# A change to a kernel

A Trainium2 kernel in raw Bass. Each change is traced through the code before it is run; then its result is given, and at the end why.

## The inputs

From the reference program:

~~~python
D_MODEL = 1024
BATCH = 1
SEQ = 256
DEPTH = 2
CHUNK = 64
Q_BLOCK = 128
NORM_EPS = 1e-6
DA_HEADS = 4
DA_DK = 64
DA_DV = 2 * DA_DK
HG_HEADS = 4
HG_DK = 128
HG_DV = 128
ML_HEADS = 4
ML_DK = 128
ML_DV = 128
ML_CONV = 4
N_BRANCH = 3
BRANCH_W = 512
D_FF = 2816
N_EXPERTS = 8
TOP_K = 2
N_DENSE = (DEPTH + 1) // 2
N_MOE = DEPTH // 2
A_QK = DA_HEADS * DA_DK
COLS = (('a_q1', A_QK), ('a_q2', A_QK), ('a_k1', A_QK), ('a_k2', A_QK),
        ('a_v', DA_HEADS * DA_DV),
        ('b_q', HG_HEADS * HG_DK), ('b_f', HG_HEADS * HG_DK),
        ('b_i', HG_HEADS * HG_DV), ('b_g', HG_HEADS * HG_DV),
        ('c_qk', 2 * ML_HEADS * ML_DK), ('c_v', ML_HEADS * ML_DV),
        ('c_o', ML_HEADS * ML_DV), ('c_i', ML_HEADS), ('c_f', ML_HEADS),
        ('gate', N_BRANCH * D_MODEL))
COL_NAMES = tuple(n for n, _ in COLS)
COL_OFFSETS = tuple(int(v) for v in np.cumsum([s for _, s in COLS])[:-1])
D_IN = sum(s for _, s in COLS)
HEAD_DIM = 64
BLOCK = 128
def setup_inputs(seed=0):
    out = dict(first_inputs(seed))
    for name, value in second_inputs(seed + 1).items():
        if name != "x":
            out[name + "_2"] = value
    return out
def setup_inputs(seed=0):
    import zlib
    import numpy as np
    out = dict(_drawn_inputs(seed))
    spreads = {}
    factors = {'norm1_w': 4.677,
     'norm2_w': 2.999,
     'c_conv_b': 6.889,
     'a_qnorm_w': 8.0,
     'a_knorm_w': 7.431,
     'a_lambda_q1': 4.753,
     'a_lambda_k1': 4.701,
     'a_lambda_q2': 5.926,
     'a_lambda_k2': 5.13,
     'a_subln_w': 8.0,
     'b_lb_logits': 3.675,
     'b_gnorm_w': 8.0,
     'c_igate_b': 64.0,
     'c_norm_w': 8.0,
     'moe_router_b': 6.972,
     'norm_g_2': 8.0,
     'fox_q_norm_2': 8.0,
     'fox_k_norm_2': 8.0,
     'dsw_q_norm_2': 8.0,
     'dsw_k_norm_2': 8.0}
    for name, (base, spread) in spreads.items():
        noise = np.random.default_rng([zlib.crc32(name.encode()), seed]).standard_normal(out[name].shape)
        drawn = base * np.exp(spread * noise) if base else spread * noise
        out[name] = __import__('jax').numpy.asarray(drawn.astype(out[name].dtype))
    for name, factor in factors.items():
        out[name] = (out[name] * factor).astype(out[name].dtype)
    return out
~~~

## The kernel

This version passes the check below. Parts that the changes do not touch are left out, as marked.

~~~python
import math
from contextlib import ExitStack, contextmanager
import numpy as np
import concourse.bass as bass
from concourse import mybir
F32 = mybir.dt.float32
I32 = mybir.dt.int32
ACT = mybir.ActivationFunctionType
ALU = mybir.AluOpType
X = mybir.AxisListType.X
P = 128
D = 1024
KC = D // P
T = 2
S = T * P
DEPTH = 2
UNIT = 2048
UC = UNIT // KC
RING = 11
RING_MIX = 7
D_FF = 2816
FG = D_FF // UC
NE = 8
EXPERT_UNITS = 3 * FG
EPS = 1e-6
NEG = -1e30
HEADS = 4
# ... lines 28 to 59 left out
def stream_plan():
    def mixer(l):
        first = [("mod", l, j) for j in range(8)] if l == 0 else []
        pairs = [(name, l, j + o) for j in range(8) for name, o in (("b", 0), ("part", 8))[:2 - l]]
# ... lines 64 to 74 left out
    before = mixer(0) + ffn("f", 0) + mixer(1)
    experts = [u for e in range(NE) for u in ffn("m", e)]
    after = [("fox", 0, j) for j in range(4 * QUADS)] + [("foxo", 0, j) for j in range(4)]
    after += [("dsw", 0, j) for j in range((3 * DG + 1) * QUADS)] + [("dswo", 0, j) for j in range(4)]
    return before, experts, after
def ring_plan():
    before, experts, after = stream_plan()
    experts = experts * 2
    fills, last, out = [0] * RING, [None] * RING, []
    at, freed = 0, {"part": 0, "": 0}
    for name, l, j in before + experts + after:
        in_ffn = name[:2] in ("w1", "w2", "w3") or (name == "part" and (l == 1 or j >= 20))
        n = RING if in_ffn else RING_MIX
        if out and n != kind:
            at = 0
        kind, s = n, at % n
# ... lines 91 to 97 left out
class Count:
    def __init__(self, sem):
        self.sem, self.n, self.turn = sem, 0, 0
    def more(self, n=1):
        self.n += n
        return self.sem, self.n + self.turn
    def at(self, n):
        return self.sem, n + self.turn
@contextmanager
def turns(eng, times, per):
    with eng.Fori(0, times) as i:
        start = {c: c.n for c in per}
        for c, n in per.items():
            c.turn = i * n
        yield i
        for c, n in per.items():
            assert c.n - start[c] == n, (c.sem, c.n - start[c], n)
            c.turn, c.n = 0, start[c] + n * times
def two_blocks(nc, stream, cols_d, rows_d, bgate_d, x_d, pos_d, out_d, stop=None):
# ... lines 117 to 125 left out
    with ctx:
        def sb(name, *shape, dt=F32):
            return ctx.enter_context(nc.sbuf_tensor(name, list(shape), dt))
        def sem(name):
            return ctx.enter_context(nc.semaphore(name))
# ... lines 131 to 133 left out
        hT = sb("hT", P, KC, S)
        RW = 2560
        RA = sb("RA", P, T, RW)
        RB = sb("RB", P, T, RW)
        YT = sb("YT", P, 3, HEADS, S)
        QT2 = sb("QT2", P, 3072)
        gates_row = sb("gates_row", P, 2, D)
        colt = sb("colt", P, N_COLS)
        rowt = sb("rowt", P, N_ROWS)
        ident = sb("ident", P, P)
        ones = sb("ones", P, P)
        tri = sb("tri", P, P)
        causal = sb("causal", P, S)
        causalT = sb("causalT", P, P)
        dist = sb("dist", P, S)
        lev = sb("lev", P, len(LEVELS), P)
        dmask = sb("dmask", P, DG, S)
        sel = sb("sel", HEADS, HEADS, P)
        cond = sb("cond", P, KC)
        modc_l = [sb(f"modc{l}", P, 48) for l in range(DEPTH)]
        A1_l = [sb(f"A1{l}", P, KC) for l in range(DEPTH)]
        A2_l = [sb(f"A2{l}", P, KC) for l in range(DEPTH)]
        junk = sb("junk", P, P)
        small = sb("small", P, 512)
        lamt = sb("lamt", P, 8)
        lbc = sb("lbc", P, 6, HEADS)
        qc66 = sb("qc66", P, 2)
        part_sum = sb("part_sum", P, 4 * UC)
        aT_sb = sb("aT_sb", P, 2, P)
        comb = sb("comb", P, T, NE)
        cosr = sb("cosr", P, T, ROT)
        sinr = sb("sinr", P, T, ROT)
        posi = sb("posi", P, T, dt=I32)
        idx = sb("idx", P, S, dt=I32)
# ... lines 168 to 173 stand in the diff
        meansq = small[:, 128:176]
        ssx = small[:, 448:450]
        ps = ctx.enter_context(nc.psum_tensor("ps", [P, 8, 512], F32))
        PART = [part_sum[:, :], QT2[:, 2048:3072]]
        gates_l = [gates_row[:, :, :], QT2[:, 0:2048].rearrange("p (a b) -> p a b", a=2)]
        psS = [ps[:, 4:6, :].rearrange("p a b -> p (a b)"), ps[:, 6:8, :].rearrange("p a b -> p (a b)")]
# ... lines 180 to 185 left out
        landed = [sem(f"landed{s}") for s in range(RING)]
        unit_done = sem("unit_done")
        burst_for_dve = sem("burst_for_dve")
        burst_for_act = sem("burst_for_act")
        dve_took = sem("dve_took")
        act_took = sem("act_took")
        dve_gave_pe = sem("dve_gave_pe")
        act_gave_pe = sem("act_gave_pe")
        dve_gave_act = sem("dve_gave_act")
        act_gave_dve = sem("act_gave_dve")
        dve_step = sem("dve_step")
        act_step = sem("act_step")
# ... lines 198 to 203 stand in the diff
        work_free = sem("work_free")
        out_ready = sem("out_ready")
        out_written = sem("out_written")
# ... lines 207 to 214 stand in the diff
            eng.wait_ge(s, v if turn is None else turn * gain[s] + v)
            return bank
        A_QT = W[:, 0:2048].rearrange("p (b s) -> p b s", b=8)
        A_SQ = W[:, 2048:3072]
        COND = W[:, 3072:4096].rearrange("p (k n) -> p k n", k=KC)
# ... lines 220 to 241 left out
        D_SQ = W[:, 7168:8192]
        F_QA = W[:, 0:1056].rearrange("p (t v d) -> p t v d", t=T, v=8)
        F_QT = [a.rearrange("p (v s) -> p v s", v=8) for a in (W[:, 1056:3104], QT2[:, 0:2048])]
        D_QT = [a.rearrange("p (v s) -> p v s", v=12) for a in (W[:, 0:3072], QT2[:, :])]
        OG = YT[:, :, :, :].rearrange("p b h s -> p (b h s)")[:, 0:T * D].rearrange("p (t d) -> p t d", t=T)
# ... lines 247 to 258 stand in the diff
        def want(stage):
            return stages.index(stage) <= last
        ATT = [(t, h) for t in range(T) for h in range(4)]
        block = ctx.enter_context(nc.Block())
        @block.tensor
        def _(pe):
            done = Count(unit_done)
            for_dve, for_act = Count(burst_for_dve), Count(burst_for_act)
            took = {"dve": Count(dve_took), "act": Count(act_took)}
            from_dve, from_act = Count(dve_gave_pe), Count(act_gave_pe)
            freed = {}
            state = {"unit": 0, "U": 0, "T": 0, "S": 0}
            def free(bank):
                if bank in freed:
                    c, n = freed[bank]
                    pe.wait_ge(*c.at(n))
            def taken_by(who, banks, key):
                c = took[who]
                c.more()
                for b in banks:
                    freed[b] = (c, c.n)
                ticket[key] = (who, c.n)
            def need(key):
                who, n = ticket[key]
                pe.wait_ge(*took[who].at(n))
            def next_bank(kind):
                banks = {"U": [0, 1], "T": [2, 3], "S": [4, 6]}[kind]
                b = banks[state[kind] % 2]
                state[kind] += 1
                free(b)
                if kind == "S":
                    free(b + 1)
                return b
            def landed_unit(turn=None, base_fill=None):
                u = state["unit"]
                state["unit"] += 1
                s, fill, _ = plan[u]
                if turn is None:
                    pe.wait_ge(landed[s], 16 * fill)
                else:
                    pe.wait_ge(landed[s], turn * (16 * 3) + 16 * fill)
# ... lines 300 to 302 left out
            def rows_unit(who, key, turn=None, tiles=T, lhs=None):
# ... lines 304 to 310 left out
                m.then_inc(unit_done, 1)
# ... lines 312 to 316 left out
            def finish(m, who, banks, key):
                c, sem_ = (for_dve, burst_for_dve) if who == "dve" else (for_act, burst_for_act)
                c.more()
                m.then_inc(sem_, 1)
                full[key] = (banks[0], sem_, c.n)
                taken_by(who, banks, key)
            def transposes(who, key, ins, width=P):
                b = next_bank("T")
                for i, a in enumerate(ins):
                    m = pe.transpose(ps[0:width, b, i * P:(i + 1) * P], a, ident[:, :])
                finish(m, who, [b], key)
            def norm_T(tag, src):
                for t in range(T):
                    pe.wait_ge(*from_dve.more())
# ... lines 331 to 349 left out
            def mod(l, units):
                for j in units:
# ... lines 352 to 356 left out
                    m.then_inc(unit_done, 1)
                    unit_full("dve", [b], ("mod", l, j))
            def diff_attention(l):
                QT = A_QT
                for t in range(T):
                    pe.wait_ge(*from_dve.more())
# ... lines 363 to 366 left out
                for t in range(T):
# ... lines 368 to 378 left out
                    for h in range(HEADS):
# ... lines 380 to 387 left out
                        pe.wait_ge(*from_dve.more())
# ... lines 389 to 398 left out
            def y_T(l, br):
                for t in range(T):
                    pe.wait_ge(*from_dve.more())
                    transposes("dve", ("yT", l, br, t), [(Y_A, Y_B, Y_C)[br][:, t, i, :] for i in range(4)])
            def hgrn(l):
# ... lines 404 to 412 left out
                for n in range(len(LEVELS) + 1):
# ... lines 414 to 417 left out
                    pe.wait_ge(*from_dve.more())
# ... lines 419 to 426 left out
                pe.wait_ge(*from_dve.more())
# ... lines 428 to 491 left out
            def merge(l, br):
                need(("yT", l, br, T - 1))
                for j in range(2):
# ... lines 495 to 500 left out
                    m.then_inc(unit_done, 1)
                    unit_full("dve", [b, b + 1], ("branch", l, br, j))
            def project(tag, src_ready):
                for t in range(T):
                    pe.wait_ge(*from_dve.more())
                    for g in range(2):
                        transposes("act", (tag, t, g), [src_ready(t, 4 * g + i) for i in range(4)])
                need((tag, T - 1, 1))
                for j in range(4):
                    rows_unit("dve", (tag + "o", j))
            def mixer(l):
                if l == 0:
                    pe.wait_ge(*from_dve.more())
                    mod(l, range(8))
                    pe.wait_ge(masks_made, 1)
                norm_T(f"n1{l}", RB)
# ... lines 517 to 522 left out
                mlstm(l)
                merge(l, 0)
                gates(l, range(8, 12))
                y_T(l, 2)
                merge(l, 1)
                merge(l, 2)
# ... lines 529 to 554 stand in the diff
                    s = landed_unit(turn)
                    need(("act", l, g))
                    for t in range(tiles):
                        for n in range(2):
                            if g == 0:
                                free(4 + 2 * t + n)
                            for k in range(2):
                                m = pe.matmul(ps[:, 4 + 2 * t + n, :], actT[:, g % 2, k, t * P:(t + 1) * P],
                                              ring[:, s, k * D + n * 512:k * D + n * 512 + 512],
                                              start=g == 0 and k == 0, stop=g == FG - 1 and k == 1)
                    m.then_inc(unit_done, 1)
                    done.more()
                    full["y", l] = (4, unit_done, done.n)
                def turn_rows(g):
                    need(("w3", l, g))
                    transposes("act", ("act", l, g), [hid[:, g % 2, t, k * P:(k + 1) * P]
                                                   for k in range(2) for t in range(tiles)])
                for g in range(FG):
                    rows_unit("act", ("w1", l, g), turn, tiles)
                    if g >= 1:
# ... lines 575 to 584 stand in the diff
                        for _ in FFN_PARTS[g - 1]:
                            skip_unit()
                        for part in parts_by[g]:
                            mod_spread(*part)
                turn_rows(FG - 1)
# ... lines 590 to 597 stand in the diff
                    swiglu(l)
                    return
                b = next_bank("T")
                for t in range(T):
                    for k in range(KC):
                        m = pe.matmul(ps[:, b, t * NE:(t + 1) * NE], hT[:, k, t * P:(t + 1) * P],
                                      col("router", k * NE, NE), start=k == 0, stop=k == KC - 1)
                finish(m, "dve", [b], "router")
                pe.wait_ge(*from_dve.more())
                b = next_bank("T")
                o = ps[:, b, 0:T * NE].rearrange("p (t e) -> p t e", t=T)
                pe.matmul(o[:, 0, :], tri[:, :], chosen[:, 0, :], start=True, stop=True)
                pe.matmul(o[:, 1, :], ones[:, :], chosen[:, 0, :], start=True, stop=False)
                pe.matmul(o[:, 1, :], tri[:, :], chosen[:, 1, :], start=False, stop=True)
                for t in range(T):
                    m = pe.matmul(ps[:, b, T * NE:(T + 1) * NE], ones[:, :], chosen[:, t, :],
                                  start=t == 0, stop=t == T - 1)
                finish(m, "dve", [b], "count")
                experts(1)
                pe.wait_ge(unit_done, done.n)
                pe.wait_ge(most_known, 1)
                more = pe.value_load(most[0:1, 0:1], min_val=0, max_val=S)
                before = {c: c.n for c in (done, for_act, for_dve)}
                with pe.If(more > P):
                    experts(2)
                with pe.Else():
                    for c, n in before.items():
                        pe.sem_inc(c.sem, c.n - n)
            def all_taken():
                for c in took.values():
                    pe.wait_ge(c.sem, c.n)
                freed.clear()
# ... lines 630 to 645 stand in the diff
            def attention(groups, tag, qk, val, qd, name, units, turn_rows):
                def score(n):
                    t, h = ATT[n]
                    b = next_bank("S")
                    for g in range(groups):
                        q, k = qk(h, g)
                        m = pe.matmul(psS[(b - 4) // 2][:, g * S:g * S + (t + 1) * P],
                                      q[:, t * P:(t + 1) * P], k[:, 0:(t + 1) * P], start=True, stop=True)
                    finish(m, "dve", [b, b + 1], (tag, "S", n))
                def product(n):
                    t, h = ATT[n]
                    b = next_bank("T")
                    for kt in range(t + 1):
                        need((tag, n, kt))
# ... lines 660 to 662 left out
                    finish(m, "dve", [b], (tag, "O", n))
# ... lines 664 to 679 left out
            def fox():
# ... lines 681 to 689 left out
                pe.wait_ge(*from_dve.more())
# ... lines 691 to 696 left out
                def turn_rows(qd):
                    QA = F_QA
                    pe.wait_ge(*from_dve.more())
# ... lines 700 to 711 left out
            def dsw():
# ... lines 713 to 715 left out
                def turn_rows(qd):
                    rows = (RA, RB)[qd % 2]
                    pe.wait_ge(*from_dve.more())
# ... lines 719 to 747 left out
        def _(sp):
            sp.dma_start(colt[:, :], cols_d).then_inc(inputs_in, 16)
            sp.dma_start(rowt[:, :], rows_d.broadcast_to([P, N_ROWS])).then_inc(inputs_in, 16)
            for l in range(DEPTH):
                sp.dma_start(gates_l[l].rearrange("p a b -> p (a b)"),
                             bgate_d[l:l + 1, :].broadcast_to([P, 2 * D])).then_inc(bgate_in, 16)
# ... lines 754 to 757 left out
            def kind(u):
                return 0 if u is None else 2 if u >= n_before else 1
            def load(u, at=None):
                s, _, prev = plan[u]
                if prev is not None:
                    sp.wait_ge(part_done if prev[1] else unit_done, prev[2])
                if s >= RING_MIX and kind(u) != kind(prev and prev[0]):
                    sp.wait_ge(work_free, kind(u))
                sp.dma_start(ring[:, s, :], stream[u if at is None else at, :, :]).then_inc(landed[s], 16)
# ... lines 767 to 770 left out
            def expert_loads(base):
                for k in range(RING):
                    load(base + k, n_before + k)
                with sp.Fori(0, NE - 1) as i:
                    for k in range(EXPERT_UNITS):
                        s = plan[base + RING + k][0]
                        sp.wait_ge(unit_done, i * EXPERT_UNITS + (base - n_parts + k + 1))
# ... lines 778 to 782 left out
            if units > n_before:
# ... lines 784 to 786 left out
                sp.wait_ge(most_known, 1)
# ... lines 788 to 790 left out
                with sp.Else():
                    for s in range(RING):
                        sp.sem_inc(landed[s], 16 * (n_experts // RING))
# ... lines 794 to 800 left out
        def _(pool):
            n = [0]
            def link(ins):
                n[0] += 1
                ins.then_inc(pool_step, 1)
                pool.wait_ge(pool_step, n[0])
            link(pool.memset(ones[:, :], 1.0))
            link(pool.memset(ident[:, :], 0.0))
            link(pool.affine_select(out=ident[:, :], in_=ident[:, :], compare_op=ALU.not_equal, fill=1.0,
                                    base=0, pattern=[[-1, P]], channel_multiplier=1))
            link(pool.affine_select(out=tri[:, :], in_=ones[:, :], compare_op=ALU.is_ge, fill=0.0,
                                    base=0, pattern=[[1, P]], channel_multiplier=-1))
            link(pool.memset(causal[:, :], 0.0))
            link(pool.affine_select(out=causal[:, P:S], in_=causal[:, P:S], compare_op=ALU.is_ge, fill=NEG,
                                    base=0, pattern=[[-1, P]], channel_multiplier=1))
            link(pool.memset(causalT[:, :], 0.0))
            link(pool.affine_select(out=causalT[:, :], in_=causalT[:, :], compare_op=ALU.is_ge, fill=NEG,
                                    base=0, pattern=[[1, P]], channel_multiplier=-1))
            link(pool.memset(sel[:, :, :], 0.0))
            link(pool.affine_select(out=sel[:, :, :], in_=sel[:, :, :], compare_op=ALU.not_equal, fill=1.0,
                                    base=0, pattern=[[-1, HEADS], [0, P]], channel_multiplier=1))
            link(pool.iota(idx[:, :], pattern=[[-1, S]], base=P, channel_multiplier=1))
            link(pool.tensor_copy(dist[:, :], idx[:, :]))
            link(pool.tensor_scalar(dmask[:, 0, 0:P], dist[:, P:S], -1.0, None, ALU.mult))
            link(pool.affine_select(out=dist[:, P:S], in_=dist[:, P:S], compare_op=ALU.is_ge, fill=0.0,
                                    base=0, pattern=[[-1, P]], channel_multiplier=1))
            link(pool.affine_select(out=dmask[:, 0, 0:P], in_=dmask[:, 0, 0:P], compare_op=ALU.is_ge, fill=0.0,
                                    base=0, pattern=[[1, P]], channel_multiplier=-1))
            link(pool.tensor_tensor(dist[:, P:S], dist[:, P:S], dmask[:, 0, 0:P], ALU.add))
            link(pool.affine_select(out=dist[:, P + 64:S], in_=dist[:, P + 64:S], compare_op=ALU.is_ge,
                                    fill=-NEG, base=-64, pattern=[[0, 64]], channel_multiplier=1))
            link(pool.iota(idx2[:, 0:P], pattern=[[1, P]], base=0, channel_multiplier=0))
            link(pool.tensor_copy(iotaf[:, :], idx2[:, 0:P]))
            link(pool.memset(lev[:, :, :], 0.0))
            for i, m in enumerate(LEVELS):
                v = lev[:, i, :].rearrange("p (n h m) -> p n h m", h=2, m=m)[:, :, 1, :]
                link(pool.memset(v, 1.0))
                link(pool.affine_select(out=v, in_=v, compare_op=ALU.is_ge, fill=0.0, base=0,
# ... lines 839 to 845 stand in the diff
            gave_pe, gave_dve = Count(act_gave_pe), Count(act_gave_dve)
            from_dve = Count(dve_gave_act)
            def link(ins, c=step):
                ins.then_inc(c.sem, 1)
                act.wait_ge(*c.more())
            def fn(out, in_, func, **kw):
                return nc.scalar.activation(out, in_, func, **kw)
            def taken(key):
                who, n = ticket[key]
                act.wait_ge({"dve": dve_took, "act": act_took}[who], n)
            def rows_out(key, dst, func=ACT.Copy, turn=None):
                b = bank_of(act, key, turn)
                tiles = dst.shape[1]
                link(fn(dst, ps[:, b, 0:tiles * UC].rearrange("p (t c) -> p t c", t=tiles), func), took)
            def blocks_out(key, dst, n=4, turn=None):
                b = bank_of(act, key, turn)
                link(fn(dst, ps[:, b, 0:n * P].rearrange("p (n s) -> p n s", n=n), ACT.Copy), took)
            def root(a):
                act.wait_ge(*from_dve.more())
                link(fn(a, a, ACT.Sqrt), gave_dve)
            def norm_T(first=False):
                if not first:
                    act.wait_ge(*from_dve.more())
                for t in range(T):
                    link(fn(RB[:, t, 0:D], x[:, t, :], ACT.Square, accum_out=ssx[:, t:t + 1]), gave_dve)
# ... lines 871 to 878 left out
            def constants():
                act.wait_ge(*from_dve.more())
                link(fn(lamt[:, 0:4], small[:, 0:4], ACT.Exp), gave_dve)
                act.wait_ge(*from_dve.more())
                link(fn(lbc[:, 2, :], lbc[:, 3, :], ACT.Sigmoid, scale=-1.0))
                softplus_of_minus_abs(lbc[:, 4, :], lbc[:, 3, :], gave_dve)
                act.wait_ge(*from_dve.more())
                link(fn(sinr[:, :, :], sinr[:, :, :], ACT.Sin))
                link(fn(cosr[:, :, :], cosr[:, :, :], ACT.Sin), gave_dve)
            def diff_attention(l):
                root(meansq[:, 0:32])
                for t in range(T):
                    nk = (t + 1) * P
                    for h in range(HEADS):
                        act.wait_ge(*from_dve.more())
# ... lines 894 to 917 left out
            def hgrn(l):
# ... lines 919 to 923 left out
                if l > 0:
                    act.wait_ge(*from_dve.more())
# ... lines 926 to 928 left out
                for i in range(len(LEVELS)):
                    act.wait_ge(*from_dve.more())
# ... lines 931 to 936 left out
                act.wait_ge(*from_dve.more())
# ... lines 938 to 945 left out
            def mlstm(l):
# ... lines 947 to 952 left out
                act.wait_ge(*from_dve.more())
                link(fn(C_EM4, C_EM4, ACT.Exp, scale=-1.0), gave_pe)
                act.wait_ge(*from_dve.more())
                link(fn(C_QK, C_QK, ACT.Silu), gave_pe)
                for h in range(HEADS):
                    act.wait_ge(*from_dve.more())
# ... lines 959 to 962 left out
                link(fn(RB[:, :, 0:2 * D], RB[:, :, 0:2 * D], ACT.Sigmoid), gave_dve)
                taken(("branch", l, 0, 1))
                gates(l, range(8, 12))
                link(fn(RB[:, :, 0:D], RB[:, :, 0:D], ACT.Sigmoid), gave_dve)
            def project(tag):
                for t in range(T):
                    for g in range(2):
                        blocks_out((tag, t, g), hT[:, 4 * g:4 * g + 4, t * P:(t + 1) * P])
            def mixer(l):
                norm_T(first=l == 0)
# ... lines 973 to 980 left out
            def swiglu(l, turn=None):
                tiles = T if turn is None else 1
                def turned(g):
                    blocks_out(("act", l, g), actT[:, g % 2, :, 0:tiles * P].rearrange("p k (t s) -> p (k t) s", s=P),
                               2 * tiles, turn)
                for g in range(FG):
                    rows_out(("w1", l, g), gate_h[:, g % 2, 0:tiles * UC].rearrange("p (t c) -> p t c", t=tiles),
# ... lines 988 to 996 stand in the diff
                    swiglu(l)
# ... lines 998 to 1005 stand in the diff
                more = act.value_load(most[0:1, 0:1], min_val=0, max_val=S)
                before = took.n
                with act.If(more > P):
                    experts(2)
                with act.Else():
                    act.sem_inc(act_took, took.n - before)
            def quad_unit(name, qd, j):
                rows_out((name, qd, j), (RA, RB)[qd % 2][:, :, j * UC:(j + 1) * UC])
            def gate_rows(qd, j):
                g = (RA, RB)[qd % 2][:, :, j * UC:(j + 1) * UC]
                link(fn(g, g, ACT.Silu), gave_dve)
            def attention(groups, tag, qd, name, units, turned):
                def exps(n):
                    t, _ = ATT[n]
                    act.wait_ge(*from_dve.more())
                    link(fn(PR[n % 2][:, 0:groups, 0:(t + 1) * P], D_S[n % 2][:, 0:groups, 0:(t + 1) * P],
                            ACT.Exp, bias=negS[:, n:n + 1], accum_out=sumS[:, n:n + 1]), gave_pe)
                more = qd + 1 < QUADS
                exps(0)
                for n, (t, _) in enumerate(ATT):
# ... lines 1026 to 1029 left out
                    for kt in range(t + 1):
                        blocks_out((tag, n, kt), PT[n % 2][:, kt, 0:groups, :], groups)
# ... lines 1032 to 1077 left out
        def _(dve):
            step, took = Count(dve_step), Count(dve_took)
            gave_pe, gave_act = Count(dve_gave_pe), Count(dve_gave_act)
# ... lines 1081 to 1083 left out
            def link(ins, c=step):
                ins.then_inc(c.sem, 1)
                dve.wait_ge(*c.more())
            def taken(key, turn=None):
                _, n = ticket[key]
                dve.wait_ge(act_took, n if turn is None else turn * gain[act_took] + n)
            def tt(out, a, b, op, c=step):
                link(v.tensor_tensor(out, a, b, op), c)
            def ts(out, a, s1, s2, op0, op1=None, c=step):
                if op1 is None:
                    link(v.tensor_scalar(out, a, s1, None, op0), c)
                else:
                    link(v.tensor_scalar(out, a, s1, s2, op0, op1), c)
            def stt(out, a, s_, b, op0, op1, c=step):
                link(v.scalar_tensor_tensor(out, a, s_, b, op0, op1), c)
# ... lines 1099 to 1186 left out
            def mod_part(l, j):
# ... lines 1188 to 1191 left out
                s, fill, _ = plan[part_units[l, j]]
                dve.wait_ge(landed[s], 16 * fill)
# ... lines 1194 to 1395 left out
            def mixer(l):
                if l == 0:
                    dve.wait_ge(inputs_in, 16 * 5)
                    dve.wait_ge(*from_act.more())
                    link(v.tensor_copy(COND, cond[:, :].unsqueeze(2).broadcast_to([P, KC, P])), gave_pe)
# ... lines 1401 to 1415 left out
                v.memset(junk[:, 0:1], 0.0).then_inc(work_free, 1)
# ... lines 1417 to 1419 left out
                add_rows(f"m{l}o", gates_l[l][:, 0, :])
            def hidden(l, turn=None):
                tiles = T if turn is None else 1
                for g in range(FG):
                    taken(("w1", l, g), turn)
# ... lines 1425 to 1441 stand in the diff
                    for i in range(4):
# ... lines 1443 to 1471 stand in the diff
                    hidden(l)
                    bank_of(dve, ("y", l))
                    for t in range(T):
                        y = ps[:, 4 + 2 * t:6 + 2 * t, :].rearrange("p a b -> p (a b)")
                        tt(RB[:, t, 0:D], y, gates_l[0][:, 1, :], ALU.mult, c=took)
                        tt(x[:, t, :], x[:, t, :], RB[:, t, 0:D], ALU.add, c=gave_act if t else step)
                    return
                b = bank_of(dve, "router")
                lg = ps[:, b, 0:T * NE].rearrange("p (t e) -> p t e", t=T)
                tt(comb[:, :, :], lg, row("rb").unsqueeze(1).broadcast_to([P, T, NE]), ALU.add, c=took)
                mx = small[:, 216:218]
# ... lines 1483 to 1498 stand in the diff
                link(v.reciprocal(mx, mx))
                tt(w_all, w_all, mx.unsqueeze(2).broadcast_to([P, T, NE]), ALU.mult)
                b = bank_of(dve, "count")
                counts = small[:, 400:424]
                link(v.tensor_copy(counts, ps[:, b, 0:24]), took)
                tt(pos_all, counts[:, 0:T * NE].rearrange("p (t e) -> p t e", t=T), chosen, ALU.mult)
# ... lines 1505 to 1522 stand in the diff
                def score(n):
                    t, h = ATT[n]
                    nk = (t + 1) * P
                    b = bank_of(dve, (tag, "S", n))
                    src = psS[(b - 4) // 2][:, 0:groups * S].rearrange("p (g k) -> p g k", g=groups)[:, :, 0:nk]
                    d = D_S[n % 2][:, 0:groups, 0:nk]
                    stt(d, src, scale, mask[:, :, S - nk:S], ALU.mult, ALU.add, c=took)
                    link(v.tensor_reduce(negS[:, n:n + 1], d, mybir.AxisListType.XY, ALU.max, negate=True), gave_act)
                def result(n):
                    t, h = ATT[n]
                    b = bank_of(dve, (tag, "O", n))
                    link(v.reciprocal(recS[:, n:n + 1], sumS[:, n:n + 1]))
                    o = qd * UC + h * 64
                    ts(OG[:, t, o:o + 64], ps[:, b, 0:64], recS[:, n:n + 1], None, ALU.mult, c=took)
# ... lines 1537 to 1547 left out
                for t in range(T):
                    o = OG[:, t, qd * UC:(qd + 1) * UC]
                    tt(o, o, rows[:, t, gate_at:gate_at + UC], ALU.mult, c=gave_pe if qd == QUADS - 1 else step)
# ... lines 1551 to 1642 left out
            v.memset(junk[:, 0:1], 0.0).then_inc(out_ready, 1)
# ... lines 1644 to 1648 left out
def lay_out(inp):
    before, experts, after = stream_plan()
# ... lines 1651 to 1721 left out
~~~

## The check

Each version is built for the chip and then run in the instruction-level simulator with its race detector on. The run must end, and the outputs must be finite and agree with the reference within bounds. A version can fail by a data race, a semaphore race, a deadlock, NaN or inf, wrong values, a read of memory that it has not written, or a refusal by the build. The simulator fills memory that was never written with NaN and refuses most reads of bytes that still belong to an earlier tile. The race detector takes semaphore waits and drains, with what follows from them, as order. Queue order serves between TensorE's matmuls and transposes, except in the row-tile case below; on another engine it does not order a compute instruction's write after an earlier compute instruction's read, whatever the distance. It also counts as data races, when nothing orders them, two engines on one PSUM bank and 32-partition quadrant, reads included; two matmuls from different row tiles of one tiling mode into one bank and quadrant; and two Pool instructions in which different Q7 cores both read or both write the same 16 partitions, the cores being counted from each operand's start partition. A wait on an engine's compute instruction covers its earlier compute instructions. Most reads of SBUF or PSUM bytes last written under another tensor's name are refused, padding included.

## Change 1, to the kernel above

~~~diff
--- before.py
+++ after.py
@@ -168,6 +168,13 @@
         idx2 = sb("idx2", P, S, dt=I32)
         iotaf = sb("iotaf", P, P)
         most = sb("most", P, 1, dt=I32)
+        lower = sb("lower", P, NE, NE)
+        token_row = sb("token_row", P, 1, dt=I32)
+        pair_row = sb("pair_row", P, 2, T, dt=I32)
+        tokw = sb("tokw", P, T, 2)
+        slot_w = sb("slot_w", P, 2)
+        tokens_d = nc.dram_tensor("rows_scratch", (S, D), F32, kind="Internal").ap()
+        slots_d = nc.dram_tensor("slots_scratch", (NE * S, D), F32, kind="Internal").ap()
         negS = small[:, 192:200]
         sumS = small[:, 200:208]
         recS = small[:, 208:216]
@@ -198,6 +205,12 @@
         pool_step = sem("pool_step")
         most_known = sem("most_known")
         part_done = sem("part_done")
+        rows_stored = sem("rows_stored")
+        slots_free = [sem(f"slots_free{i}") for i in range(2)]
+        token_known = sem("token_known")
+        token_rows_in = sem("token_rows_in")
+        pairs_known = sem("pairs_known")
+        pair_in = [sem(f"pair_in{i}") for i in range(4)]
         masks_made = sem("masks_made")
         inputs_in = sem("inputs_in")
         bgate_in = sem("bgate_in")
@@ -207,8 +220,9 @@
         ticket = {}
         stages = ["mix0", "ffn0", "mix1", "moe", "fox", "dsw"]
         last = stages.index(stop) if stop else len(stages) - 1
-        gain = {unit_done: EXPERT_UNITS, burst_for_act: FG + 1, burst_for_dve: 4,
-                act_took: 2 * FG + 1, dve_took: FG + 5, dve_gave_pe: 2, dve_step: 12}
+        gain = {unit_done: EXPERT_UNITS, burst_for_act: FG, burst_for_dve: 3,
+                act_took: 2 * FG, dve_took: FG + 4, dve_gave_pe: 1, dve_step: 14,
+                dve_gave_act: 1}
         full = {}
         def bank_of(eng, key, turn=None):
             bank, s, v = full[key]
@@ -247,12 +261,12 @@
         gate_h = RA[:, 0, 0:1024].rearrange("p (n c) -> p n c", n=2)
         hid = RA[:, 0, 1024:2048].rearrange("p (n t c) -> p n t c", n=2, t=T)
         actT = RA[:, 1, 0:1024].rearrange("p (n k s) -> p n k s", n=2, k=2)
-        moe_sum = RB[:, :, 1024:2048]
+        pair_rows = [[RB[:, t, 1024 * i:1024 * (i + 1)] for t in range(T)] for i in range(2)]
         flatY = YT[:, :, :, :].rearrange("p b h s -> p (b h s)")
         slot_rows = flatY[:, 0:D]
-        pick = flatY[:, D:D + S].rearrange("p (t s) -> p t s", t=T)
-        pick_w = flatY[:, D + S:D + 2 * S].rearrange("p (t s) -> p t s", t=T)
-        spread = flatY[:, D + 2 * S:D + 3 * S]
+        token_rows = flatY[:, D:2 * D]
+        pick = flatY[:, 2 * D:2 * D + S].rearrange("p (t s) -> p t s", t=T)
+        pairs = [part_sum[:, 128 * i:128 * (i + 1)].rearrange("p (t i e) -> p t i e", t=T, i=NE) for i in range(2)]
         route = lambda o, n: small[:, o:o + T * n].rearrange("p (t e) -> p t e", t=T)
         pos9, w9 = route(300, NE + 1), route(320, NE + 1)
         pos_all, w_all, chosen = route(340, NE), route(356, NE), route(372, NE)
@@ -529,26 +543,20 @@
                 if l == 0:
                     mod_spread(0, 4)
                 project(f"m{l}", lambda t, i: RA[:, t, i * P:(i + 1) * P])
-            def gather(l, first):
+            def slot_tokens(l, first):
                 pe.wait_ge(*from_dve.more())
+                b = next_bank("T")
+                for t in range(T):
+                    m = pe.matmul(ps[:, b, 0:2], pick[:, t, :], tokw[:, t, :], start=t == 0, stop=t == T - 1)
+                finish(m, "dve", [b], ("tok0" if first else "tok", l))
+            def token_columns(l, first, turn=None):
+                if first:
+                    pe.wait_ge(token_rows_in, 16 * (1 + (l - 1) * (NE + 1)))
+                else:
+                    pe.wait_ge(token_rows_in, turn * 16 + 16 * (2 + (l - 1) * (NE + 1)))
                 for g in range(2):
-                    b = next_bank("T")
-                    for i in range(4):
-                        for t in range(T):
-                            k = 4 * g + i
-                            m = pe.matmul(ps[:, b, i * P:(i + 1) * P], RB[:, t, k * P:(k + 1) * P], pick[:, t, :],
-                                          start=t == 0, stop=t == T - 1)
-                    finish(m, "dve", [b], ("pick0" if first else "pick", l, g))
-            def scatter(l):
-                need(("y", l, 0))
-                need(("spread", l))
-                for t in range(T):
-                    b = 6 - 2 * t
-                    free(b)
-                    for n in range(2):
-                        m = pe.matmul(ps[:, b + n, :], spread[:, t * P:(t + 1) * P],
-                                      slot_rows[:, n * 512:(n + 1) * 512], start=True, stop=True)
-                    finish(m, "dve", [b, b + 1], ("back", l, t))
+                    transposes("dve", ("pick0" if first else "pick", l, g),
+                               [token_rows[:, (4 * g + i) * P:(4 * g + i + 1) * P] for i in range(4)])
             def swiglu(l, turn=None):
                 tiles = T if turn is None else 1
                 def down(g):
@@ -575,10 +583,9 @@
                         turn_rows(g - 1)
                     rows_unit("dve", ("w3", l, g), turn, tiles)
                     if turn is not None and g == 2:
-                        pe.wait_ge(*from_dve.more())
-                        transposes("act", ("spread", l), [pick_w[:, t, :] for t in range(T)])
+                        slot_tokens(l, False)
                     if turn is not None and g == FG - 1:
-                        gather(l, False)
+                        token_columns(l, False, turn)
                     if g >= 1:
                         down(g - 1)
                     if turn is None and g >= 1:
@@ -590,8 +597,6 @@
                 down(FG - 1)
                 for t in range(tiles):
                     taken_by("dve", [4 + 2 * t, 5 + 2 * t], ("y", l, t))
-                if turn is not None:
-                    scatter(l)
             def ffn(l):
                 norm_T(f"n2{l}", RB)
                 if l == 0:
@@ -630,16 +635,16 @@
             def experts(l):
                 all_taken()
                 state["T"] = 0
-                gather(l, True)
+                slot_tokens(l, True)
+                token_columns(l, True)
                 all_taken()
                 state["U"] = state["T"] = 0
                 d0, a0 = took["dve"].n, took["act"].n
                 with turns(pe, NE, {c: gain[c.sem] for c in
                                     (done, for_act, for_dve, took["dve"], took["act"], from_dve)}) as i:
                     u0 = state["unit"]
-                    freed.update({0: (took["act"], a0), 1: (took["dve"], d0 - 5), 2: (took["act"], a0),
-                                  3: (took["act"], a0), 4: (took["dve"], d0), 5: (took["dve"], d0),
-                                  6: (took["dve"], d0 - 1), 7: (took["dve"], d0 - 1)})
+                    freed.update({0: (took["act"], a0), 1: (took["dve"], d0 - 3), 2: (took["dve"], d0 - 1),
+                                  3: (took["act"], a0), 4: (took["dve"], d0), 5: (took["dve"], d0)})
                     swiglu(l, i)
                     state["unit"] = u0 + NE * EXPERT_UNITS
                 all_taken()
@@ -839,7 +844,38 @@
                                         pattern=[[-2 * m, P // (2 * m)], [0, m]], channel_multiplier=1))
                 link(pool.affine_select(out=v, in_=v, compare_op=ALU.is_ge, fill=0.0, base=m - 1,
                                         pattern=[[2 * m, P // (2 * m)], [0, m]], channel_multiplier=-1))
+            link(pool.iota(idx2[:, 0:T], pattern=[[P, T]], base=0, channel_multiplier=1))
+            link(pool.tensor_copy(tokw[:, :, 0:1], idx2[:, 0:T].unsqueeze(2)))
+            link(pool.memset(lower[:, :, :], 1.0))
+            link(pool.affine_select(out=lower[:, :, :], in_=lower[:, :, :], compare_op=ALU.is_gt, fill=0.0,
+                                    base=0, pattern=[[1, NE], [-1, NE]], channel_multiplier=0))
             pool.memset(junk[:, :], 0.0).then_inc(masks_made, 1)
+            def token_gather():
+                pool.indirect_dma_start(
+                    token_rows, None, tokens_d, bass.IndirectOffsetOnAxis(ap=token_row[:, 0:1], axis=0),
+                ).then_inc(token_rows_in, 16)
+            def gathers(l):
+                for e in range(NE + 1):
+                    pool.wait_ge(token_known, 1 + e + (l - 1) * (NE + 1))
+                    token_gather()
+            if want("moe"):
+                pool.wait_ge(rows_stored, 16 * T)
+                gathers(1)
+                pool.wait_ge(most_known, 1)
+                more = pool.value_load(most[0:1, 0:1], min_val=0, max_val=S)
+                with pool.If(more > P):
+                    gathers(2)
+                with pool.Else():
+                    pool.sem_inc(slots_free[1], 16 * (NE + 1))
+                pool.wait_ge(pairs_known, 1)
+                for i in range(2):
+                    for free in slots_free:
+                        pool.wait_ge(free, 16 * (NE + i))
+                    for t in range(T):
+                        pool.indirect_dma_start(
+                            pair_rows[i][t], None, slots_d,
+                            bass.IndirectOffsetOnAxis(ap=pair_row[:, i, t:t + 1], axis=0),
+                        ).then_inc(pair_in[2 * i + t], 16)
         @block.scalar
         def _(act):
             step, took = Count(act_step), Count(act_took)
@@ -988,9 +1024,11 @@
                              ACT.Silu, turn)
                     if g >= 1:
                         turned(g - 1)
-                    if turn is not None and g == 2:
-                        blocks_out(("spread", l), spread.rearrange("p (t s) -> p t s", t=T), T, turn)
                 turned(FG - 1)
+                if turn is not None:
+                    act.wait_ge(*from_dve.more())
+                    act.dma_start(slots_d[bass.ds(turn * S + P * (l - 1), P), :],
+                                  slot_rows).then_inc(slots_free[l - 1], 16)
             def ffn(l):
                 norm_T()
                 if l == 0:
@@ -998,8 +1036,10 @@
                     return
                 act.wait_ge(*from_dve.more())
                 link(fn(comb[:, :, :], comb[:, :, :], ACT.Exp), gave_dve)
+                for t in range(T):
+                    act.dma_start(tokens_d[t * P:(t + 1) * P, :], RB[:, t, 0:D]).then_inc(rows_stored, 16)
                 def experts(l):
-                    with turns(act, NE, {took: gain[act_took]}) as i:
+                    with turns(act, NE, {c: gain[c.sem] for c in (took, from_dve)}) as i:
                         swiglu(l, i)
                 experts(1)
                 act.wait_ge(most_known, 1)
@@ -1425,17 +1465,25 @@
                     b = bank_of(dve, ("w3", l, g), turn)
                     tt(hid[:, g % 2, 0:tiles, :], view(b, tiles, UC),
                        gate_h[:, g % 2, 0:tiles * UC].rearrange("p (t c) -> p t c", t=tiles), ALU.mult, c=took)
-                    if turn is not None and g == FG - 3:
+                    if turn is not None and g == 0:
                         picks(1)
+                    if turn is not None and g == 3:
+                        slot_token(l, "tok", turn)
                     if turn is None and g >= 1:
                         for p in FFN_PARTS[g - 1]:
                             mod_part(*p)
                         for p in parts_by[g]:
                             mod_spread(*p)
             def picks(e):
+                link(v.tensor_copy(tokw[:, :, 1:2], w9[:, :, e:e + 1]))
                 for t in range(T):
                     ts(pick[:, t, :], iotaf[:, :], pos9[:, t, e:e + 1], None, ALU.is_equal,
                        c=gave_pe if t else step)
+            def slot_token(l, name, turn=None):
+                b = bank_of(dve, (name, l), turn)
+                link(v.tensor_copy(slot_w[:, 1:2], ps[:, b, 1:2]))
+                link(v.tensor_copy(token_row[:, :], ps[:, b, 0:1]), took)
+                v.memset(junk[:, 0:1], 0.0).then_inc(token_known, 1)
             def picked(l, name, turn=None):
                 for g in range(2):
                     b = bank_of(dve, (name, l, g), turn)
@@ -1443,29 +1491,31 @@
                         k = 4 * g + i
                         ts(hT[:, k, 0:P], ps[:, b, i * P:(i + 1) * P], A2_l[1][:, k:k + 1],
                            modc_l[1][:, 24 + k:25 + k], ALU.mult, ALU.add, c=took if i == 3 else step)
-            def experts(l):
+            def experts(l, then=None):
                 ts(pos9[:, :, 0:NE], pos_all, -float(P * (l - 1)), None, ALU.add)
                 link(v.memset(pos9[:, :, NE:NE + 1], -1.0))
                 link(v.tensor_copy(w9[:, :, 0:NE], w_all))
                 link(v.memset(w9[:, :, NE:NE + 1], 0.0))
+                dve.sem_inc(slots_free[l - 1], 16)
                 picks(0)
+                slot_token(l, "tok0")
+                link(v.tensor_copy(slot_w[:, 0:1], slot_w[:, 1:2]))
+                if then:
+                    then()
                 picked(l, "pick0")
-                with turns(dve, NE, {c: gain[c.sem] for c in (took, step, gave_pe)}) as i:
-                    for t in range(T):
-                        ts(pick_w[:, t, :], iotaf[:, :], pos9[:, t, 0:1], w9[:, t, 0:1], ALU.is_equal, ALU.mult,
-                           c=gave_pe if t else step)
+                with turns(dve, NE, {c: gain[c.sem] for c in (took, step, gave_pe, gave_act)}) as i:
                     hidden(l, i)
                     picked(l, "pick", i)
                     for a in (pos9, w9):
                         nxt = route(400, NE)
                         link(v.tensor_copy(nxt, a[:, :, 1:NE + 1]))
                         link(v.tensor_copy(a[:, :, 0:NE], nxt))
+                    dve.wait_ge(slots_free[l - 1], i * 16 + 16)
                     bank_of(dve, ("y", l), i)
-                    link(v.tensor_copy(slot_rows, ps[:, 4:6, :].rearrange("p a b -> p (a b)")), took)
-                    for t in range(T):
-                        b = bank_of(dve, ("back", l, t), i)
-                        tt(moe_sum[:, t, :], ps[:, b:b + 2, :].rearrange("p a b -> p (a b)"), moe_sum[:, t, :],
-                           ALU.add, c=took)
+                    for n in range(2):
+                        stt(slot_rows[:, n * 512:(n + 1) * 512], ps[:, 4 + n, :], slot_w[:, 0:1],
+                            gates_l[1][:, 1, n * 512:(n + 1) * 512], ALU.mult, ALU.mult, c=took if n else step)
+                    link(v.tensor_copy(slot_w[:, 0:1], slot_w[:, 1:2]), gave_act)
             def ffn(l):
                 norm_T(f"n2{l}", A2_l[l], modc_l[l][:, 24:32])
                 if l == 0:
@@ -1483,16 +1533,15 @@
                 link(v.tensor_reduce(mx, comb[:, :, :], X, ALU.max))
                 tt(comb[:, :, :], comb[:, :, :], mx.unsqueeze(2).broadcast_to([P, T, NE]), ALU.subtract, c=gave_act)
                 cnt = small[:, 220:236].rearrange("p (t e) -> p t e", t=T)
-                link(v.memset(cnt, 0.0))
-                link(v.memset(moe_sum, 0.0))
                 dve.wait_ge(*from_act.more())
-                for t in range(T):
-                    for e in range(NE):
-                        me = comb[:, t, e:e + 1]
-                        stt(cnt[:, t, :], comb[:, t, :], me, cnt[:, t, :], ALU.is_lt, ALU.add)
-                        if e + 1 < NE:
-                            stt(cnt[:, t, e + 1:NE], comb[:, t, e + 1:NE], me, cnt[:, t, e + 1:NE],
-                                ALU.is_equal, ALU.add)
+                mine = comb[:, :, :].unsqueeze(3).broadcast_to([P, T, NE, NE])
+                other = comb[:, :, :].unsqueeze(2).broadcast_to([P, T, NE, NE])
+                low8 = lower[:, :, :].unsqueeze(1).broadcast_to([P, T, NE, NE])
+                tt(pairs[0], other, mine, ALU.is_gt)
+                tt(pairs[1], other, mine, ALU.is_equal)
+                tt(pairs[1], pairs[1], low8, ALU.mult)
+                tt(pairs[0], pairs[0], pairs[1], ALU.add)
+                link(v.tensor_reduce(cnt, pairs[0], X, ALU.add))
                 ts(chosen, cnt, 2.0, None, ALU.is_lt, c=gave_pe)
                 tt(w_all, chosen, comb[:, :, :], ALU.mult)
                 link(v.tensor_reduce(mx, w_all, X, ALU.add))
@@ -1505,18 +1554,33 @@
                 ts(pos_all, pos_all, -1.0, None, ALU.add)
                 link(v.tensor_reduce(mx[:, 0:1], counts[:, T * NE:], X, ALU.max))
                 v.tensor_copy(most[:, :], mx[:, 0:1]).then_inc(most_known, 1)
-                experts(1)
+                def pair_rows_known():
+                    tt(pairs[1], chosen.unsqueeze(2).broadcast_to([P, T, NE, NE]), low8, ALU.mult)
+                    link(v.tensor_reduce(cnt, pairs[1], X, ALU.add))
+                    at = route(416, NE)
+                    for e in range(NE):
+                        ts(at[:, :, e:e + 1], pos_all[:, :, e:e + 1], float(e * S), None, ALU.add)
+                    for i in range(2):
+                        is_it = route(432, NE)
+                        ts(is_it, cnt, float(i), None, ALU.is_equal)
+                        tt(is_it, is_it, chosen, ALU.mult)
+                        tt(is_it, is_it, at, ALU.mult)
+                        link(v.tensor_reduce(mx, is_it, X, ALU.add))
+                        link(v.tensor_copy(pair_row[:, i, :], mx))
+                    v.memset(junk[:, 0:1], 0.0).then_inc(pairs_known, 1)
+                experts(1, pair_rows_known)
                 dve.wait_ge(most_known, 1)
                 more = dve.value_load(most[0:1, 0:1], min_val=0, max_val=S)
-                before = {c: c.n for c in (took, step, gave_pe)}
+                before = {c: c.n for c in (took, step, gave_pe, gave_act)}
                 with dve.If(more > P):
                     experts(2)
                 with dve.Else():
                     for c, n in before.items():
                         dve.sem_inc(c.sem, c.n - n)
-                for t in range(T):
-                    tt(RB[:, t, 0:D], moe_sum[:, t, :], gates_l[1][:, 1, :], ALU.mult)
-                    tt(x[:, t, :], x[:, t, :], RB[:, t, 0:D], ALU.add, c=gave_act if t else step)
+                for i in range(2):
+                    for t in range(T):
+                        dve.wait_ge(pair_in[2 * i + t], 16)
+                        tt(x[:, t, :], x[:, t, :], pair_rows[i][t], ALU.add, c=gave_act if i and t else step)
             def attention(groups, tag, mask, scale, qd, norm_rows, turned):
                 rows, gate_at = (RA, RB)[qd % 2], 3 * groups * UC
                 dve.wait_ge(*from_act.more())
~~~

### Trace

1. Hunks in order.
- Buffers: adds `lower`, `token_row`, `pair_row`, `tokw`, `slot_w` and DRAM `tokens_d`, `slots_d`.
- Semaphores: adds `rows_stored`, `slots_free[2]`, `token_known`, `token_rows_in`, `pairs_known`, `pair_in[4]`.
- `gain`: new per-turn counts.
- Views: `moe_sum`, `pick_w`, `spread` go; `pair_rows` (RB), `token_rows` (YT), `pairs` (part_sum) come.
- PE: `gather` and `scatter` go; `slot_tokens` and `token_columns` come; the `freed` map changes.
- Pool: constants, token gathers, pair gathers.
- ACT: stores RB rows, and slot rows once per turn.
- DVE: `picks`, `slot_token`, `experts`, ranking, `pair_rows_known`, final adds.

2. Per-turn counts, with FG = 2816/256 = 11.
- `dve_took`: 11 w3 + 1 tok + 2 pick + 1 y = 15 = FG+4.
- `act_took`: 11 w1 + 11 turned = 22.
- `burst_for_dve`: 1 + 2 = 3; `burst_for_act`: 11.
- `dve_gave_pe`: 1, from `picks(1)`.
- `dve_step`: picks 2, slot_w 1, picked 6, shifts 4, first `stt` 1 = 14.
- `dve_gave_act`: 1, the last copy.

All asserts in `turns` hold.

3. Ranking: is the tie rule kept? `lower` with pattern `[[1, NE], [-1, NE]]` and `is_gt` keeps 1 where i > j. `other > mine`, plus equal with j < i, counts the experts ahead of i, as the old loop did. `pairs` uses part_sum columns 0 to 255 of 1024, written before it is read. Closed.

4. Token gather. `tokw` column 0 is p + 128t, from `pool.iota(idx2[:, 0:T], pattern=[[P, T]]...)`, and column 1 is the weight. The pick product gives [slot, 2], so the index reaches `token_row` as a whole number up to 255. An empty slot gives token 0 and weight 0. Pool waits `token_known` 1 to 9 for l=1, and DVE signals once before the loop and 8 times in it. PE waits 16 first, then `turn * 16 + 32`: 32 in turn 0, 144 in turn 7. Can two gathers share `token_rows_in` in flight? `slot_token` at g == 3 follows the previous `picked`, whose banks came from transposes after PE's wait. They are serial, which also protects `token_row` and `token_rows`.

5. Slot stores and pair gathers. DVE adds 16 once and each ACT DMA adds 16. Turn i waits `i * 16 + 16` before rewriting `slot_rows`, so store i starts only after store i-1 has landed in full; the Trainium skill's page on DMA warns that two DMAs in flight on one semaphore can blur a count, and here only one is. Pool waits 128 for pair 0. A token's lower chosen expert is at most 6, and 16 + 7·16 = 128 covers stores 0 to 6. Pair 1 waits 144. With at most 128 tokens per expert, the Pool `Else` adds 144 to `slots_free[1]`. RB columns 0:1024 may be overwritten, because Pool has waited `rows_stored` 32. Closed.

6. Take order of tok. PE issues tok after w3(2), so its relative ticket is 4 and that of w3(3) is 5. DVE takes w3(3) fourth and tok fifth. Can PE reuse the tok bank early? T index: tr0=0, tr1=1, tok=2 (bank 2), tr2=3, tr3=4 (bank 2). `free(2)` at tr3 accepts 4, but `turn_rows(3)` first does `need(("w3", l, 3))`, which waits for 5 and so for the tok copy. Closed.

7. Banks across turns. T indices 0 to 13: tr2..tr9 are 3 to 10, the token columns are 11 (bank 3) and 12 (bank 2), and tr10 is 13 (bank 3). The map's bank 2 = `d0 - 1` (second pick), bank 3 = `a0`, bank 1 = `d0 - 3` (w3(10)) and banks 4 and 5 = `d0` all name the right last takers. PSUM is guarded.

8. The removed block also held waits. `scatter` began with `need(("y", l, 0))`. DVE takes y after `picked(l, "pick", i)`, so that wait also ordered the next turn's reads of `hT` after DVE's rewrite. What replaces it? The reader is `rows_unit("act", ("w1", l, 0), turn, tiles)` of turn i+1; gate and up products take `hT` as their operand, which `picked` fills with `ts(hT[:, k, 0:P], ...)` for k = 0 to 7.

9. PE waits from the token columns of turn 0 to w1(0) of turn 1:
- token columns g=0 in bank 3, take `d0 - 2` (d0 counted at the turn's end); g=1 in bank 2, take `d0 - 1`.
- `down(9)`: `need(("act", l, 9))`, on ACT.
- `turn_rows(10)`: `need(("w3", l, 10))`, take `d0 - 3`; `free(3)`, the g=0 pick, take `d0 - 2`.
- `down(10)`: `need(("act", l, 10))`, on ACT.
- w1(0) of turn 1: `landed`, then `free(0)` = `(took["act"], a0)`.

The g=0 half, k = 0 to 3, is ordered. The g=1 half, k = 4 to 7, is take `d0 - 1`, and no wait listed reaches it.

10. Could another path supply it? ACT's take `a0` is the act(10) copy, gated by `burst_for_act`; ACT's own `act.wait_ge(*from_dve.more())` comes after that take, so PE's wait does not inherit it. `landed` comes from SP, which waits on `unit_done`, a PE count. `free(1)` at w3(0) asks `d0 - 3`. `free(2)` asking `d0 - 1` arrives at `turn_rows(0)` in g = 1, after w1(0), w3(0) and w1(1) have read all eight chunks. Banks 4 and 5, asking `d0`, are freed in `down(0)`, also later. Turn 0 is safe through `all_taken()`; turns 1 to 7 are not.

11. The body of `rows_unit` is partly left out. Its printed head and calls pass no pick key, and `swiglu` has no wait before its first unit. The old order is fully explained by `scatter`. In time, DVE's last four `ts` may well finish before PE arrives, so values could come out right; the detector asks for order by waits, and none covers k = 4 to 7.

12. Remaining places. DVE's y `stt` has one PSUM input, an SBUF scalar and an SBUF row: legal. `slot_w` column 0 is replaced only after that use. `at` at small[416:432] reuses the end of `counts` after its reduction is linked. The skipped `experts(2)` adds `gave_act` in DVE's `Else`, matching ACT's count.

13. Ranking: the sums, routing and DMA counts close. The first open access is DVE's second-half `hT` write against PE's w1(0) read in turn 1, whose order went with `scatter`'s `need`. It recurs every later turn, whatever the routing. The forecast is a data race on `hT`; the remaining doubt is the unprinted part of `rows_unit`.

Verdict before the run: it fails with a data race (chance of passing: 14 in 100).

### Result

The version failed with a data race.

~~~text
RaceCondition: Single-core race (core 0)
READ(hT) without proper synchronization with prior op WRITE(hT) which is DVE instruction #1124, but this READ is only synchronized with DVE instructions through #1123.
Prior Instruction I-12761 : DVE TensorScalarPtr wait:S[burst_for_dve]>=R[DVE_tmp_12758] out=[dt.float32@hT_set+1024:[[2048, 128], [1, 128]]] in=[dt.float32@ps_set+1024:[[4096, 128], [1, 128]], dt.float32@A21_set+4:[[8, 128], [1, 1]], dt.float32@modc1_set+28:[[48, 128], [1, 1]]] op0=AluOpType.mult reverse0=False op1=AluOpType.add reverse1=False apply_transpose=False is_tensor_scalar_addr=False is_scalar_tensor_tensor=False is_tensor_tensor_scan=False negate_second_output=False  update:S[dve_step]++1
Current Instruction I-3230 :  PE Matmult out=[dt.float32@ps_set:[[4096, 128], [1, 256]]] in=[dt.float32@ring_set+1024:[[22528, 128], [1, 256]], dt.float32@hT_set+1024:[[2048, 128], [1, 128]]] start_tensor_calc=False stop_tensor_calc=False tile_size=(128, 128) tile_position=(0, 0) 
Prior Instruction Traceback:
  File 
~~~

## Trying a fix

Step 9 found it: `hT_set+1024` is chunk k = 4, the first write of `picked`'s g = 1 half, DVE #1124, while the w1(0) Matmult is ordered only through #1123. The repair must make PE wait for `("pick", l, 1)` before the next turn.

~~~diff
--- before.py
+++ after.py
@@ -598,4 +598,6 @@
                 for t in range(tiles):
                     taken_by("dve", [4 + 2 * t, 5 + 2 * t], ("y", l, t))
+                if turn is not None:
+                    need(("pick", l, 1))
             def ffn(l):
                 norm_T(f"n2{l}", RB)
~~~

The new wait asks for `d0 - 1` at the turn's end, so the next w1(0) follows all eight `hT` writes, in both expert passes. No increment is added and `gain` stays. DVE reaches that take without y, so no deadlock follows. The remaining risk is a second fault behind the first: pair 0's gather runs while store 7 may be in flight, safe by rows but perhaps not to a coarse detector. Chance of passing: 77 in 100.

The patched version passed the check.

The run confirms the cause: the added wait ended the report on `hT`, and the forecast's worry over store 7 brought no failure; the patched version was not run on a chip. The patch cures the fault. PE gives up starting w1(0) before chunks 4 to 7 are written, and the wait after the last turn adds nothing that `all_taken()` lacks. `swiglu` serves both passes, so no other place needs mending.

## Why change 1 failed

The rule is in the statement of the check: between these two engines only waits and drains, and what follows from them, give order. Before the change, `need(("y", l, 0))` in `scatter` asked for a take that DVE makes after all of `picked`. The Trainium skill's architecture page says that engines run in parallel and that unsynced access to one memory is a real hazard. A chip could therefore multiply by the previous expert's tokens.

The trace in hindsight. Steps 8 to 10 decided it and hold: `scatter`'s wait was lost, and "The g=1 half, k = 4 to 7, is take `d0 - 1`, and no wait listed reaches it". Step 9's place of `landed` and step 11's view of `rows_unit` rested on left-out lines; the result settles that no hidden wait covered chunk 4. The trace named no second fault, and the patched version showed none. Step 5 closed the slot stores by the rows actually picked: store 7 may still be in flight when pair 0 starts, but it writes the rows of expert 7, which pair 0 does not pick. The patched version's run reported no race there.

To carry over. When a block that holds waits is removed, list those waits and check that each pair of accesses they ordered is still ordered. In a loop this includes the next turn's first reads against the last writes of the turn before. A wait on the first half's count does not cover the second half.
